# A change to a kernel

A Trainium2 kernel in Tile for eight cores. Each change is traced through the code before it is run; then its result is given, and at the end why.

## The inputs

From the reference program:

~~~python
D_MODEL = 1024
BATCH = 1
SEQ = 512
DEPTH = 1
EPS = 1e-5
GLA_HEADS = 4
GLA_DK = 128
GLA_DV = 256
GLA_RANK = 16
GLA_TAU = 16.0
GLA_CHUNK = 64
GLA_QK_DIM = GLA_HEADS * GLA_DK
GLA_V_DIM = GLA_HEADS * GLA_DV
SSD_DINNER = 2 * D_MODEL
SSD_HEADDIM = 64
SSD_HEADS = SSD_DINNER // SSD_HEADDIM
SSD_GROUPS = 4
SSD_HPG = SSD_HEADS // SSD_GROUPS
SSD_STATE = 128
SSD_CONV = 4
SSD_CONV_PAD = (1, 2)
SSD_CHUNK = 64
SSD_BC_DIM = SSD_GROUPS * SSD_STATE
SSD_CONV_DIM = SSD_DINNER + 2 * SSD_BC_DIM
N_EXPERTS = 32
TOP_K = 4
D_FF = D_MODEL
SWIGLU_LIMIT = 7.0
SWIGLU_ALPHA = 1.702
MOE_BLOCK = 128
IN_WIDTHS = (GLA_QK_DIM, GLA_QK_DIM, GLA_V_DIM, GLA_V_DIM, GLA_RANK, GLA_RANK,
             SSD_DINNER, SSD_CONV_DIM, 2 * SSD_HEADS, D_MODEL, D_MODEL)
D_IN_PROJ = sum(IN_WIDTHS)
kernel_name = 'hybrid_gla_ssd_moe_block'
_drawn_inputs = setup_float32
def setup_float32(seed: int = 0) -> dict:
    key = jax.random.key(0)
    ks = iter(jax.random.split(key, 32))
    nrm = lambda shape, scale: jax.random.normal(next(ks), shape, jnp.float32) * scale
    gain = lambda shape: 1.0 + nrm(shape, 0.02)
    L = DEPTH
    u = jax.random.uniform(next(ks), (2, L, SSD_HEADS), jnp.float32)
    dt0 = jnp.exp(u * (math.log(0.1) - math.log(0.001)) + math.log(0.001))
    dt_bias = dt0 + jnp.log(-jnp.expm1(-dt0))
    a_log = jnp.log(jax.random.uniform(next(ks), (2, L, SSD_HEADS), jnp.float32, 1.0, 16.0))
    return {
        'x': nrm((BATCH, SEQ, D_MODEL), 1.0),
        'norm_mix_g': gain((L, D_MODEL)),
        'w_in': nrm((L, D_MODEL, D_IN_PROJ), D_MODEL ** -0.5),
        'gla_fw2_f': nrm((L, GLA_RANK, GLA_QK_DIM), GLA_RANK ** -0.5),
        'gla_fb_f': nrm((L, GLA_QK_DIM), 0.1),
        'gla_fw2_b': nrm((L, GLA_RANK, GLA_QK_DIM), GLA_RANK ** -0.5),
        'gla_fb_b': nrm((L, GLA_QK_DIM), 0.1),
        'gla_norm_g': gain((L, GLA_DV)),
        'conv_w': nrm((L, SSD_CONV, SSD_CONV_DIM), SSD_CONV ** -0.5),
        'conv_b': nrm((L, SSD_CONV_DIM), 0.02),
        'dt_bias_f': dt_bias[0],
        'dt_bias_b': dt_bias[1],
        'a_log_f': a_log[0],
        'a_log_b': a_log[1],
        'ssd_d': 1.0 + nrm((L, SSD_HEADS), 0.1),
        'ssd_norm_g': gain((L, SSD_DINNER)),
        'w_up_gla': nrm((L, GLA_V_DIM, D_MODEL), GLA_V_DIM ** -0.5),
        'w_up_ssd': nrm((L, SSD_DINNER, D_MODEL), SSD_DINNER ** -0.5),
        'w_out': nrm((L, D_MODEL, D_MODEL), D_MODEL ** -0.5),
        'norm_ffn_g': gain((L, D_MODEL)),
        'w_router': nrm((L, D_MODEL, N_EXPERTS), D_MODEL ** -0.5),
        'b_router': nrm((L, N_EXPERTS), 0.01),
        'w1': nrm((L, N_EXPERTS, D_MODEL, 2 * D_FF), D_MODEL ** -0.5),
        'b1': nrm((L, N_EXPERTS, 2 * D_FF), 0.01),
        'w2': nrm((L, N_EXPERTS, D_FF, D_MODEL), D_FF ** -0.5),
        'b2': nrm((L, N_EXPERTS, D_MODEL), 0.01),
        'norm_final_g': gain((D_MODEL,)),
    }
def setup_float32(seed=0):
    import zlib
    import numpy as np
    out = dict(_drawn_inputs(seed))
    spreads = {}
    factors = {'gla_norm_g': 2.956, 'b1': 8.0, 'b2': 8.0, 'norm_final_g': 2.845}
    for name, (base, spread) in spreads.items():
        noise = np.random.default_rng([zlib.crc32(name.encode()), seed]).standard_normal(out[name].shape)
        drawn = base * np.exp(spread * noise) if base else spread * noise
        out[name] = jnp.asarray(drawn.astype(out[name].dtype))
    for name, factor in factors.items():
        out[name] = (out[name] * factor).astype(out[name].dtype)
    return out
def setup_inputs():
    return {k: jnp.asarray(v).astype(jnp.bfloat16) for k, v in setup_float32(0).items()}
~~~

## The kernel

This version passes the check below. Parts that the changes do not touch are left out, as marked.

~~~python
import numpy as np
import ml_dtypes
import concourse.bass as bass
from concourse import mybir
ACT = mybir.ActivationFunctionType
ALU = mybir.AluOpType
BF = mybir.dt.bfloat16
F32 = mybir.dt.float32
HF = mybir.dt.float16
EPS = 1e-5
EXT = 16384
CAP = 128
GROUPS = [list(range(8))]
C8 = ("core_a", "core_b", "hbm")
C4 = ("core_a", "core_b")
def input_shard_spec():
    return {
        "gla_fw2_f": (None, None, C4),
        "gla_fw2_b": (None, None, C4),
        "gla_fb_f": (None, C4),
        "gla_fb_b": (None, C4),
        "dt_bias_f": (None, C8),
# ... lines 23 to 62 left out
def kernel(tc, ins, outs):
# ... lines 64 to 75 left out
    with st:
        cp = st.enter_context(tc.sbuf_pool(name="cp", bufs=1))
        mixst = contextlib.ExitStack()
        ov = st.enter_context(tc.sbuf_pool(name="ov", bufs=1))
        ps = st.enter_context(tc.psum_pool(name="ps", bufs=8))
        def pst(shape=(128, 512), dt=F32):
            return ps.tile(list(shape), dt, tag="ps", name="ps")
        def after(later, earlier):
            tc.add_manual_dep(later.ins, earlier.ins.name, mybir.DependencyInfo(mybir.DependencyClass.NoSync, mybir.DependencyReason.DATA), reason="issue order")
        class Reg:
            def __init__(self, base, size):
                self.cur, self.end = base, base + size
            def tile(self, shape, dt, name, **kw):
                n = int(np.prod(shape[1:])) * (4 if dt == F32 else 2)
                o = self.cur
                self.cur = o + (n + 31) // 32 * 32
                assert self.cur <= self.end, (name, self.cur, self.end)
                return ov.tile(shape, dt, name=name, offset=o)
            def ring(self, shape, dt, name, bufs):
                return [self.tile(shape, dt, name + str(i)) for i in range(bufs)]
        SL = 16384
        def slot(i, n=1):
            return Reg(i * SL, n * SL)
        def chunk_src(e, nm):
            if nm == "c":
                w = ins["w2"][0, e].rearrange("(k p) (j c) -> j p k c", p=128, j=2)
                return [w[j] for j in range(2)]
            m = "ab".index(nm)
            w = ins["w1"][0, e].rearrange("(k p) (j m c) -> j m p k c", p=128, j=2, m=2)
            return [w[j, m] for j in range(2)]
        order = [(0, "a"), (0, "b"), (1, "a"), (0, "c"), (1, "b"), (2, "a"), (1, "c"), (2, "b"), (3, "a"), (2, "c"), (3, "b"), (3, "c")]
        wt = {}
        def load_chunk(i, sl, gate=None, halves=2):
            e, nm = order[i]
            t = slot(sl).tile([128, 8, 1024], BF, name="wc%d" % i)
            if gate is not None:
                g.tensor_copy(out=t[0:1, 0:1, 0:1024:512].rearrange("p k c -> p c k")[:, 0:halves], in_=gate[:, 0:halves])
            wt[e, nm] = t
            for j in range(halves):
                load_half(i, j)
        def load_half(i, j, gate=None, k0=0, k1=8):
            e, nm = order[i]
            t = wt[e, nm]
            if gate is not None:
                g.tensor_copy(out=t[0:1, k0 : k0 + 1, j * 512 : j * 512 + 1], in_=gate)
            nc.sync.dma_start(out=t[:, k0:k1, j * 512 : (j + 1) * 512], in_=chunk_src(e, nm)[j][:, k0:k1])
        cb = cp.tile([128, 2048], BF, name="cb")
        cf = cp.tile([128, 168], F32, name="cf")
        identh = cp.tile([128, 128], HF, name="identh")
        ncap = cp.tile([128, 1], F32, name="ncap")
        g.memset(ncap[:], -float(CAP))
        epsc = cp.tile([128, 1], F32, name="epsc")
        g.memset(epsc[:], EPS)
        rA = slot(2)
        x_sb = rA.tile([128, 4, 1024], BF, name="x_sb")
        xn = rA.tile([128, 4, 1024], HF, name="xn")
# ... lines 132 to 139 left out
        w_ld = rW.tile([128, 8, 40], BF, name="w_ld")
# ... lines 141 to 143 left out
        colb = cp.tile([128, 80], BF, name="colb")
        cols = cp.tile([128, 80], F32, name="cols")
        g.memset(colb[:], 0.0)
        cpos = [0]
        def col(src, n=1, parts=slice(0, 128), at=None):
            o = cpos[0] if at is None else at
            if at is None:
                cpos[0] += n
            g.dma_start(out=colb[parts, o : o + n], in_=src)
            return cols[:, o : o + n]
# ... lines 154 to 156 left out
        ss = ap.tile([128, 4], F32, name="ss")
        rstd = ap.tile([128, 4], F32, name="rstd")
        xnT = rX.tile([128, 8, 512], HF, name="xnT")
        junk = rW.tile([128, 1024], BF, name="junk")
        junk2 = rW.tile([128, 1024], BF, name="junk2")
# ... lines 162 to 188 left out
        fw2 = cp.tile([32, 2, 128], BF, name="fw2")
# ... lines 190 to 201 left out
        def load_w(name, off, n):
            t = rW.tile([128, 8, n], BF, name=name)
            nc.sync.dma_start(out=t[:], in_=win[0, :, bass.ds(off, n)].rearrange("(kt p) c -> p kt c", p=128))
            return t
# ... lines 206 to 215 left out
        after(v.tensor_copy(out=cols[:, 8:12], in_=colb[:, 8:12]), i_xt)
# ... lines 217 to 223 left out
        cbx = cp.tile([1, 256], BF, name="cbx")
# ... lines 225 to 234 left out
        wr_b = cp.tile([128, 8, 32], BF, name="wr_b")
        g.dma_start(out=wr_b[:], in_=ins["w_router"][0].rearrange("(k p) c -> p k c", p=128))
        br_bc = cp.tile([64, 32], BF, name="br_bc")
        g.dma_start(out=br_bc[:], in_=ins["b_router"][0:1, :].partition_broadcast(64))
        x_own = cp.tile([64, 1024], BF, name="x_own")
        for q in range(4):
            g.dma_start(out=x_own[q * 16 : (q + 1) * 16, :], in_=ins["x"][0, bass.ds(pid * 16 + q * 128, 16), :])
        b2_sb = cp.tile([32, 1024], BF, name="b2_sb")
        g.dma_start(out=b2_sb[:], in_=ins["b2"][0])
        g.tensor_copy(out=cols[:, c2:c3], in_=colb[:, c2:c3])
        gainh = cp.tile([128, 18], HF, name="gainh")
# ... lines 246 to 248 left out
        def projT(w, c0=0, n=128):
            p_ = pst()
            for k in range(8):
                pe.matmul(p_[0:n, :], lhsT=w[:, k, c0 : c0 + n], rhs=xnT[:, k, :], start=(k == 0), stop=(k == 7))
            return p_
        with tc.manual_schedule(engines={mybir.EngineType.PE}):
            p_ld = projT(w_ld, 0, 40)
            lrT = ap.tile([32, 512], HF, name="lrT")
            v.tensor_copy(out=lrT[:], in_=p_ld[0:32, :])
            R8 = slice(32, 40)
            ea = ap.tile([128, 1], F32, name="ea")
            s.activation(out=ea[R8, :], in_=dts[R8, 1:2], func=ACT.Exp)
            rw = rS.tile([128, 7, 512], F32, name="rw")
            LA, A_, B_, T1, T2, T3, DT = range(7)
            PC, T4 = T1, T2
            tinyc = ap.tile([128, 1], F32, name="tinyc")
            g.memset(tinyc[:], 1e-18)
            onec = ap.tile([128, 1], F32, name="onec")
            v.memset(onec[:], 1.0)
            def R(k):
                return rw[R8, k, :]
# ... lines 270 to 280 left out
            PA = ap.tile([128, 512], BF, name="PA")
            PB = ap.tile([128, 512], BF, name="PB")
# ... lines 283 to 293 left out
            rf = ap.tile([128, 12], F32, name="rf")
# ... lines 295 to 300 left out
            bd = ap.tile([128, 8, 4], F32, name="bd")
# ... lines 302 to 304 left out
            acts = []
            def silu2(dst, p_):
                th = th_r[thc[0] % 2]
                thc[0] += 1
                w = p_.shape[-1]
                acts.append(s.activation(out=th[:, 0:w], in_=p_, func=ACT.Tanh, scale=0.5))
                v.scalar_tensor_tensor(out=dst, in0=th[:, 0:w], scalar=1.0, in1=p_, op0=ALU.add, op1=ALU.mult)
            q_ps = projT(w_q)
            qT = ap.tile([128, 512], HF, name="qT")
            s.activation(out=qT[:], in_=q_ps[:], func=ACT.Copy, scale=128.0 ** -0.5)
            k_ps = projT(w_k)
            kT = ap.tile([128, 512], HF, name="kT")
            v.tensor_copy(out=kT[:], in_=k_ps[:])
            gw = rX.tile([128, 4, 512], F32, name="gw")
            bc_ = ap.tile([128, 2, 2, 8], F32, name="bc_")
# ... lines 320 to 339 left out
            xp = ap.tile([128, 4, 516], HF, name="xp")
            dg = ap.tile([128, 4, 4, 128], BF, name="dg")
# ... lines 342 to 356 left out
            v_sb = ap.tile([128, 4, 128], HF, name="v_sb")
            v.tensor_copy(out=v_sb[:].rearrange("p t c -> p (t c)"), in_=v_ps[:])
            pl = cp.tile([128, 4, 512], HF, name="pl")
# ... lines 360 to 365 left out
            onesf = ap.tile([128, 128], F32, name="onesf")
            v.memset(onesf[:], 1.0)
            pe.matmul(p_r[:, 0:32], lhsT=onesf[R8, :], rhs=bd[R8].rearrange("p r i -> p (r i)"), start=True, stop=True)
            arefB = ap.tile([128, 8, 4], F32, name="arefB")
# ... lines 370 to 375 left out
            alT = ap.tile([128, 4, 8], F32, name="alT")
            beT = ap.tile([128, 4, 4, 8], F32, name="beT")
# ... lines 378 to 389 left out
            zs = ap.tile([128, 4, 256], HF, name="zs")
# ... lines 391 to 397 left out
            w_us = [slot(3 + i).tile([128, 8, 1024], BF, name="w_us%d" % i) for i in range(2)]
            w_ug = slot(5).tile([128, 8, 1024], BF, name="w_ug")
            w_o = slot(6).tile([128, 8, 1024], BF, name="w_o")
# ... lines 401 to 407 left out
            BC = ap.tile([128, 2, 512], HF, name="BC")
            xb_ = ap.tile([128, 512], F32, name="xb_")
# ... lines 410 to 415 left out
            xs2 = ap.tile([128, 4, 256], HF, name="xs2")
# ... lines 417 to 440 left out
            CBs = ap.tile([128, 4, 512], HF, name="CBs")
# ... lines 442 to 448 left out
            ld = ap.tile([128, 2, 512], F32, name="ld")
            rG = Reg(ap.cur, 10752)
            qd = ap.tile([128, 2, 512], BF, name="qd")
            kd = ap.tile([128, 2, 512], BF, name="kd")
            qo = ap.tile([128, 2, 3, 128], HF, name="qo")
            ko = ap.tile([128, 2, 768], HF, name="ko")
            kofs = {}
            for d in range(2):
                L = cum[d]
# ... lines 458 to 465 left out
                for n in range(3):
                    I = n + 1 if d == 0 else n
# ... lines 468 to 477 left out
            xbt = ap.tile([128, 2, 6, 256], BF, name="xbt")
            xofs = {}
            for d in range(2):
                off = 0
                for n in range(3):
                    I = n + 1 if d == 0 else n
# ... lines 484 to 493 left out
            Dx = ap.tile([128, 4, 4, 64], BF, name="Dx")
            dbf = ap.tile([128, 4], F32, name="dbf")
# ... lines 496 to 498 left out
            Wd = rC.tile([128, 4, 512], BF, name="Wd")
# ... lines 500 to 504 left out
            y2h = rC.tile([128, 4, 256], HF, name="y2h")
# ... lines 506 to 529 left out
            xoT = cp.tile([128, 512], BF, name="xoT")
# ... lines 531 to 534 left out
            b1r = cp.tile([64, 128], BF, name="b1r")
            g.dma_start(out=b1r[:], in_=ins["b1"][0].rearrange("e (f p) -> (e f) p", p=128))
            b1c = cp.tile([128, 4, 16], F32, name="b1c")
# ... lines 538 to 541 left out
            wr = cp.tile([128, 8, 32], F32, name="wr")
            after(v.tensor_tensor(out=wr[:], in0=wr_b[:], in1=gfn.unsqueeze(2).to_broadcast([128, 8, 32]), op=ALU.mult), i_dt)
            yT = cp.tile([128, 2, 512], HF, name="yT")
# ... lines 545 to 552 left out
            yx = cp.tile([128, 8, 2, 64], HF, name="yx")
            plx = cp.tile([128, 8, 4, 64], HF, name="plx")
            a2a = dict(rearrange="R P (q S p) -> S P R (q p)", sizes=dict(q=4, p=16))
            with tc.manual_schedule(engines={mybir.EngineType.Pool}), tc.collective(replica_groups=GROUPS, shared_outs=[yx[:], plx[:]], sems=3) as cc:
# ... lines 557 to 559 left out
                nc.sync.dma_start(out=w_o[:, 6:8, :], in_=ins["w_out"][0].rearrange("(k p) c -> p k c", p=128)[:, 6:8, :])
                cc.wait_inc(cc.sems[0], inc, acquire=[yx[:]])
                cc.wait_inc(cc.sems[1], inc2, acquire=[plx[:, :, 0:3, :]])
                sqy = Wd[:, 0:2, :].rearrange("p a b -> p (a b)")
                yxf = yx[:].rearrange("p r c t -> p (r c t)")
                i_sa = s.activation(out=sqy[:, 0:512], in_=yxf[:, 0:512], func=ACT.Square)
                i_sv = v.tensor_tensor(out=sqy[:, 512:1024], in0=yxf[:, 512:1024], in1=yxf[:, 512:1024], op=ALU.mult)
                S_sb = ap.tile([128, 4, 512], HF, name="S_sb")
                df = [pst(), pst()]
                for d in range(2):
                    for I in range(4):
                        bl = slice(I * 128, (I + 1) * 128)
                        pe.matmul(df[d][:, bl], lhsT=kd[:, d, bl], rhs=qd[:, d, bl], start=True, stop=True)
                dm = ap.tile([128, 2, 512], HF, name="dm")
                for d, m in ((0, maskf), (1, maskb)):
                    v.tensor_tensor(out=r4(dm[:, d]), in0=r4(df[d][:]), in1=m.unsqueeze(1).to_broadcast([128, 4, 128]), op=ALU.mult)
                for J in range(4):
                    p_ = pst()
                    for I in range(4):
                        bl = slice(I * 128, (I + 1) * 128)
                        if I == J:
                            continue
                        d = 0 if I > J else 1
                        n = I - 1 if d == 0 else I
                        o = kofs[d, I] + J * 128
                        pe.matmul(p_[:, bl], lhsT=ko[:, d, o : o + 128], rhs=qo[:, d, n, :], start=True, stop=True)
                    if J > 0:
                        s.copy(out=S_sb[:, J, 0 : J * 128], in_=p_[:, 0 : J * 128])
                    if J < 3:
                        v.tensor_copy(out=S_sb[:, J, (J + 1) * 128 :], in_=p_[:, (J + 1) * 128 :])
                    bl = slice(J * 128, (J + 1) * 128)
                    v.tensor_tensor(out=S_sb[:, J, bl], in0=dm[:, 0, bl], in1=dm[:, 1, bl], op=ALU.add)
                o_ps = pst()
                for J in range(4):
                    pe.matmul(o_ps[:], lhsT=v_sb[:, J, :], rhs=S_sb[:, J, :], start=(J == 0), stop=(J == 3))
                for c0 in range(0, 512, 256):
                    i_oc = (s.copy if c0 else v.tensor_copy)(out=pl[:, 3, c0 : c0 + 256], in_=o_ps[:, c0 : c0 + 256])
                    after(i_oc, i_sa if c0 else i_sv)
                    if c0 == 0:
                        i_ov = i_oc
                inc3 = cc.remote_dma_broadcast_einops(plx[:, :, 3, :], pl[:, 3, :], remote_sem=cc.sems[2], **a2a)
                load_chunk(3, 7, gate=pl[0:1, 3, 0:2].unsqueeze(2))
                cc.wait_inc(cc.sems[2], inc3, acquire=[plx[:, :, 3, :]])
        bp = Reg(8 * SL, 3 * SL + EXT)
        bq = Reg(10 * SL, SL + EXT)
        def norm_rst(sq, n, scale, name):
            p_ = pst()
            for i in range(n):
                m_ = pe.matmul(p_[:, 0:256], lhsT=ones, rhs=sq[:, :, i, :], start=(i == 0), stop=(i == n - 1))
            r_ = rG.tile([128, 256], F32, name=name)
            rh = rG.tile([128, 256], HF, name=name + "h")
            i_ = s.activation(out=r_[:], in_=p_[:, 0:256], func=ACT.Ln, scale=scale, bias=epsc[:, 0:1])
            after(i_, i_pl)
            s.activation(out=rh[:], in_=r_[:], func=ACT.Exp, scale=-0.5)
            return rh, m_
        i_pl = s.preload_act_table_set("natural_log_exp_and_others")
        for a_ in acts + [i_es, i_tn, i_cb]:
            after(i_pl, a_)
        rsy, _ = norm_rst(sqy.rearrange("p (g h t) -> p g h t", g=4, h=4), 4, 0.25 / 512, "rsy")
        yg = bq.tile([128, 16, 64], HF, name="yg")
        yg16 = bq.tile([128, 16, 64], HF, name="yg16")
        i_yg = v.tensor_tensor(out=yg[:], in0=yx[:].rearrange("p r c t -> p (r c) t"), in1=sngh.unsqueeze(2).to_broadcast([128, 16, 64]), op=ALU.mult)
        after(i_yg, i_ov)
        v.tensor_tensor(out=yg16[:].rearrange("p (g h) t -> p g h t", h=4), in0=yg[:].rearrange("p (g h) t -> p g h t", h=4), in1=rsy[:].rearrange("p (g t) -> p g t", g=4).unsqueeze(2).to_broadcast([128, 4, 4, 64]), op=ALU.mult)
        pp = [pst(), pst()]
        prev = None
        for kh in range(2):
            for m in range(8):
                for k in range(8):
                    i_ = pe.matmul(pp[kh][:, m * 64 : (m + 1) * 64], lhsT=w_us[kh][:, k, m * 128 : (m + 1) * 128], rhs=yg16[:, kh * 8 + k, :], start=(k == 0), stop=(k == 7))
                    if prev is not None:
                        after(i_, prev)
            prev = i_
            if kh == 0:
                sqo = rG.tile([128, 512], BF, name="sqo")
                o_in = plx[:, :, 3, :]
                g8 = lambda a: a.rearrange("p (r t) -> p r t", r=8)
                s.activation(out=g8(sqo[:]), in_=o_in, func=ACT.Square)
                rso, i_so = norm_rst(sqo[:].rearrange("p (g h t) -> p g h t", g=4, h=2), 2, 1.0 / 256, "rso")
                after(i_so, prev)
                prev = i_so
        og = rG.tile([128, 8, 64], HF, name="og")
        og16 = rG.tile([128, 8, 64], HF, name="og16")
# ... lines 643 to 649 left out
        m1 = bq.tile([128, 8, 64], HF, name="m1")
        m2 = bq.tile([128, 8, 64], HF, name="m2")
        m3 = bq.tile([128, 8, 64], HF, name="m3")
        mx = bp.tile([128, 8, 64], HF, name="mx")
        v.scalar_tensor_tensor(out=m2[:], in0=plx[:, :, 1, :], scalar=1.0, in1=g8(pp[0][:]), op0=ALU.add, op1=ALU.mult)
        v.scalar_tensor_tensor(out=m3[:], in0=plx[:, :, 1, :], scalar=1.0, in1=g8(pp[1][:]), op0=ALU.add, op1=ALU.mult)
        g.tensor_tensor(out=m2[:], in0=m2[:], in1=m3[:], op=ALU.add)
        for mh in range(2):
            mb = slice(mh * 4, mh * 4 + 4)
            v.scalar_tensor_tensor(out=m1[:, mb], in0=plx[:, mb, 0, :], scalar=1.0, in1=pg[mh][:, 0:256].rearrange("p (r t) -> p r t", r=4), op0=ALU.add, op1=ALU.mult)
            v.tensor_tensor(out=mx[:, mb], in0=m1[:, mb], in1=m2[:, mb], op=ALU.add)
        load_chunk(4, 3, gate=yg16[0:1, 0:2, 0:1])
        load_chunk(5, 4, halves=0)
        load_half(5, 0, gate=og16[0:1, 0:1, 0:1], k1=4)
        gfin_bc = bp.tile([64, 1024], BF, name="gfin_bc")
        p_h = [pst(), pst()]
        hT = bq.tile([128, 8, 64], F32, name="hT")
        hTf = hT[:].rearrange("p k t -> p (k t)")
        sqh = bq.tile([128, 8, 64], BF, name="sqh")
        for m in range(8):
            for k in range(8):
                pe.matmul(p_h[m // 4][:, (m % 4) * 64 : (m % 4) * 64 + 64], lhsT=w_o[:, k, m * 128 : (m + 1) * 128], rhs=mx[:, k, :], start=(k == 0), stop=(k == 7))
        for mh in range(2):
            fb = slice(mh * 256, mh * 256 + 256)
            v.scalar_tensor_tensor(out=hTf[:, fb], in0=p_h[mh][:, 0:256], scalar=0.5, in1=xoT[:, fb], op0=ALU.mult, op1=ALU.add)
            s.activation(out=sqh[:].rearrange("p k t -> p (k t)")[:, fb], in_=hTf[:, fb], func=ACT.Square)
        p_l = pst()
        p_t = [pst(), pst()]
# ... lines 678 to 680 left out
        for k in range(8):
            j_ = pe.matmul(p_l[0:64, 32:33], lhsT=sqh[:, k, :], rhs=ones[:, 0:1], start=(k == 0), stop=(k == 7))
            after(j_, i_)
        for k in range(8):
            after(pe.transpose(p_t[k // 4][0:64, (k % 4) * 128 : (k % 4) * 128 + 128], hT[:, k, :], identf), j_)
        hs = bp.tile([64, 8], F32, name="hs")
        s.activation(out=hs[:, 0:1], in_=p_l[0:64, 32:33], func=ACT.Ln, scale=1.0 / 1024, bias=epsc[0:64, 0:1])
        s.activation(out=hs[:, 1:2], in_=hs[:, 0:1], func=ACT.Exp, scale=-0.5)
        lg = bq.tile([64, 32], F32, name="lg")
        v.scalar_tensor_tensor(out=lg[:], in0=p_l[0:64, 0:32], scalar=hs[:, 1:2], in1=br_bc[:], op0=ALU.mult, op1=ALU.add)
        m8 = bp.tile([64, 8], F32, name="m8")
        v.max(out=m8[:], in_=lg[:])
        nmx = bp.tile([64, 1], F32, name="nmx")
        v.tensor_scalar(out=nmx[:], in0=m8[:, 0:1], scalar1=-1.0, scalar2=None, op0=ALU.mult)
        el = bq.tile([64, 32], F32, name="el")
        i_el = s.activation(out=el[:], in_=lg[:], func=ACT.Exp, bias=nmx[:, 0:1])
        v.scalar_tensor_tensor(out=el[:], in0=lg[:], scalar=m8[:, 3:4], in1=el[:], op0=ALU.is_ge, op1=ALU.mult, accum_out=hs[:, 2:3])
        v.reciprocal(out=hs[:, 3:4], in_=hs[:, 2:3])
        payg = bp.tile([64, 32], HF, name="payg")
        i_pg = v.tensor_scalar(out=payg[:], in0=el[:], scalar1=hs[:, 3:4], scalar2=None, op0=ALU.mult)
        pay = bp.tile([64, 1024], HF, name="pay")
        i_p0 = s.activation(out=pay[:, 0:512], in_=p_t[0][0:64, :], func=ACT.Copy, scale=hs[:, 1:2])
        i_p1 = v.tensor_scalar(out=pay[:, 512:1024], in0=p_t[1][0:64, :], scalar1=hs[:, 1:2], scalar2=None, op0=ALU.mult)
        after(i_p1, i_pg)
        ev = bp.tile([128, 4, 1024], HF, name="ev")
        eg = bp.tile([128, 4, 32], HF, name="eg")
        with tc.manual_schedule(engines={mybir.EngineType.Pool}):
            with tc.collective(replica_groups=GROUPS, shared_outs=[ev[:], eg[:]], sems=3) as cc:
                pat = dict(repeat="R (q p) f -> S (R p) q f", sizes=dict(q=4))
                inc0 = cc.remote_dma_broadcast_einops(ev[:, :, 0:512], pay[:, 0:512], remote_sem=cc.sems[0], **pat)
                inc1 = cc.remote_dma_broadcast_einops(eg[:], payg[:], remote_sem=cc.sems[1], **pat)
                inc2 = cc.remote_dma_broadcast_einops(ev[:, :, 512:1024], pay[:, 512:1024], remote_sem=cc.sems[2], **pat)
                load_half(5, 0, gate=pay[0:1, 512:513].unsqueeze(1), k0=4)
                load_half(5, 1, gate=pay[0:1, 512:513].unsqueeze(1))
                load_chunk(6, 5, gate=pay[0:1, 512:514].unsqueeze(2))
                load_chunk(7, 6, gate=pay[0:1, 512:514].unsqueeze(2))
                cc.wait_inc(cc.sems[1], inc1, acquire=[eg[:]])
                cc.wait_inc(cc.sems[0], inc0, acquire=[ev[:, :, 0:512]])
                cc.wait_inc(cc.sems[2], inc2, acquire=[ev[:, :, 512:1024]])
        p_ = pst((128, 512), HF)
        pe.transpose(p_[0:32, 0:64], payg[:], identh[0:64, 0:64])
        gT = bp.tile([32, 64], HF, name="gT")
        s.copy(out=gT[:], in_=p_[0:32, 0:64])
        h = bp.tile([64, 1024], F32, name="h")
        for n in range(2):
            s.copy(out=h[:, n * 512 : (n + 1) * 512], in_=p_t[n][0:64, :])
        Gl = bp.tile([128, 4, 4], HF, name="Gl")
        v.tensor_copy(out=Gl[:], in_=eg[:, :, bass.ds(pidv * 4, 4)])
        M = bp.tile([128, 4, 4], HF, name="M")
        v.tensor_scalar(out=M[:], in0=Gl[:], scalar1=0.0, scalar2=None, op0=ALU.is_gt)
        p_p = pst()
        Mf = M[:].rearrange("p q e -> p (q e)")
        pe.matmul(p_p[:, 0:16], lhsT=upper, rhs=Mf, start=True, stop=False)
        for q in range(3):
            pe.matmul(p_p[:, (q + 1) * 4 : 16], lhsT=ones, rhs=M[:, q : q + 1, :].to_broadcast([128, 3 - q, 4]), start=False, stop=(q == 2))
        pm = bp.tile([128, 16], F32, name="pm")
        v.scalar_tensor_tensor(out=pm[:], in0=p_p[:, 0:16], scalar=1.0, in1=Mf, op0=ALU.add, op1=ALU.mult)
        P = bp.tile([128, 4, 4, 128], BF, name="P")
        xg = bp.tile([128, 8, 512], BF, name="xg")
        gs = bp.tile([128, 4], F32, name="gs")
        PT = bp.tile([128, 4, 512], BF, name="PT")
        act_r = bp.ring([128, 8, 128], BF, "act", 2)
        gt_r = bp.ring([128, 512], BF, "gt", 2)
        ln_r = bp.ring([128, 512], BF, "ln", 2)
        tht_r = bp.ring([128, 512], HF, "tht", 2)
        Yg = bp.tile([128, 4, 1024], HF, name="Yg")
        yt = [t[:, 0, :].rearrange("p (c s) -> p c s", s=128) for t in (pl, yT)]
# ... lines 748 to 755 left out
        cnt4 = bp.tile([128, 4], mybir.dt.int32, name="cnt4")
        v.tensor_scalar(out=cnt4[:], in0=p_n[:, 0:4], scalar1=1.0, scalar2=float(CAP), op0=ALU.max, op1=ALU.min)
        def build_P(e, dep=None):
            for q in range(4):
                i_ = v.tensor_scalar(out=P[:, q, e, :], in0=iota1, scalar1=pm[:, q * 4 + e : q * 4 + e + 1], scalar2=None, op0=ALU.is_equal)
                if dep is not None:
                    after(i_, dep)
        regs = {}
        ET = mybir.EngineType
        eng_t = {pe: ET.PE, v: ET.DVE, s: ET.Activation}
        def load_lengths(eng, e, dep=None):
            ld_, n = nc.values_load_multi_w_load_instructions(
                cnt4[0:1, e : e + 1], engines=[eng_t[eng]], min_val=1, max_val=CAP, skip_runtime_bounds_check_because="cnt4 is clamped to 1 .. CAP where it is made"
            )
            if dep is not None:
                after(ld_[0], dep)
            r = eng.shape_register(e)
            regs[eng, e] = (r, eng.move_shape([r], [[(1, n[0])]]))
        def sh(eng, e, a):
            return a.shape_from_register(regs[eng, e][0])
        def gather(e, dyn=True):
            p_x = [pst(), pst()]
            last = {}
            for k in range(8):
                for q in range(4):
                    o_, i_ = p_x[k // 4][:, (k % 4) * 128 : (k % 4) * 128 + 128], P[:, q, e, :]
                    m_ = pe.matmul(sh(pe, e, o_) if dyn else o_, lhsT=ev[:, q, k * 128 : (k + 1) * 128], rhs=sh(pe, e, i_) if dyn else i_, start=(q == 0), stop=(q == 3))
                    if dyn:
                        after(m_, regs[pe, e][1])
            last[pe] = m_
            se = slice(e * 128, (e + 1) * 128)
            for k in range(8):
                o_, i_ = xg[:, k, se], p_x[k // 4][:, (k % 4) * 128 : (k % 4) * 128 + 128]
                eng = v if k < 4 else s
                if dyn:
                    o_, i_ = sh(eng, e, o_), sh(eng, e, i_)
                if k < 4:
                    m_ = v.tensor_scalar(out=o_, in0=i_, scalar1=gfn[:, k : k + 1], scalar2=None, op0=ALU.mult)
                else:
                    m_ = s.activation(out=o_, in_=i_, func=ACT.Copy, scale=gfn[:, k : k + 1])
                if dyn:
                    after(m_, regs[eng, e][1])
                last[eng] = m_
            return last
        def gates():
            p_g = pst()
            for e in range(4):
                for q in range(4):
                    pe.matmul(p_g[:, e : e + 1], lhsT=P[:, q, e, :], rhs=Gl[:, q, e : e + 1], start=(q == 0), stop=(q == 3))
            v.tensor_scalar(out=gs[:], in0=p_g[:, 0:4], scalar1=-0.5, scalar2=None, op0=ALU.mult)
        def transpose_P(e):
            p_ = pst((128, 512), BF)
            for q in range(4):
                pe.transpose(p_[:, q * 128 : (q + 1) * 128], P[:, q, e, :], ident)
            s.copy(out=PT[:, e, :], in_=p_[:])
        def first(e, m, w, dyn):
            act = act_r[e % 2]
            def sd(eng, a):
                return a.shape_from_register(regs[eng, e][0]) if dyn else a
            def order_(i, eng):
                if dyn:
                    after(i, regs[eng, e][1])
            pgt, pln = pst(), pst()
            for j, p_ in ((0, pgt), (1, pln)):
                for f in range(4):
                    c = j * 512 + f * 128
                    for k in range(8):
                        order_(pe.matmul(sd(pe, p_[:, f * 128 : (f + 1) * 128]), lhsT=w[:, k, c : c + 128], rhs=sd(pe, xg[:, k, e * 128 : (e + 1) * 128]), start=(k == 0), stop=(k == 7)), pe)
            gt, ln, th = gt_r[m], ln_r[m], tht_r[m]
            for f in range(4):
                fb = slice(f * 128, (f + 1) * 128)
                order_(v.tensor_scalar(out=sd(v, gt[:, fb]), in0=sd(v, pgt[:, fb]), scalar1=b1c[:, e, m * 4 + f : m * 4 + f + 1], scalar2=7.0, op0=ALU.add, op1=ALU.min), v)
            s.activation(out=th[:], in_=gt[:], func=ACT.Tanh, scale=0.851)
            for f in range(4):
                fb = slice(f * 128, (f + 1) * 128)
                order_(s.activation(out=sd(s, ln[:, fb]), in_=sd(s, pln[:, fb]), func=ACT.Relu, scale=-1.0, bias=b1c[:, e, 8 + m * 4 + f : 9 + m * 4 + f]), s)
            v.tensor_scalar(out=ln[:], in0=ln[:], scalar1=14.0, scalar2=-8.0, op0=ALU.min, op1=ALU.add)
            v.tensor_tensor(out=gt[:], in0=gt[:], in1=ln[:], op=ALU.mult)
            v.scalar_tensor_tensor(out=act[:, m * 4 : m * 4 + 4, :].rearrange("p f s -> p (f s)"), in0=th[:], scalar=1.0, in1=gt[:], op0=ALU.add, op1=ALU.mult)
        def second(e, wc, ns=(0, 1)):
            for n in ns:
                p_ = pst()
                for f in range(8):
                    pe.matmul(p_[:], lhsT=act_r[e % 2][:, f, :], rhs=wc[:, f, n * 512 : (n + 1) * 512], start=(f == 0), stop=(f == 7))
                s.activation(out=Yg[:, e, n * 512 : (n + 1) * 512], in_=p_[:], func=ACT.Copy, scale=gs[:, e : e + 1])
        def second_T(e, wc, ns=(0, 1)):
            act = act_r[e % 2]
            p_y = {n: pst() for n in ns}
            for n in ns:
                for c in range(4):
                    for f in range(8):
                        after(pe.matmul(sh(pe, e, p_y[n][:, c * 128 : (c + 1) * 128]), lhsT=wc[:, f, n * 512 + c * 128 : n * 512 + (c + 1) * 128], rhs=sh(pe, e, act[:, f, :]), start=(f == 0), stop=(f == 7)), regs[pe, e][1])
            for n in ns:
                for c in range(4):
                    src, dst = p_y[n][:, c * 128 : (c + 1) * 128], yt[n][:, c, :]
                    if n == 0 or len(ns) == 1:
                        after(v.tensor_copy(out=sh(v, e, dst), in_=sh(v, e, src)), regs[v, e][1])
                    else:
                        after(s.activation(out=sh(s, e, dst), in_=sh(s, e, src), func=ACT.Copy), regs[s, e][1])
        def second_back(e, ns=(0, 1)):
            for n in ns:
                p_ = pst((128, 512), HF)
                for c in range(4):
                    pe.transpose(p_[:, c * 128 : (c + 1) * 128], yt[n][:, c, :], identh[:])
                if n == 0:
                    s.activation(out=Yg[:, e, 0:512], in_=p_[:], func=ACT.Copy, scale=gs[:, e : e + 1])
                else:
                    v.tensor_scalar(out=Yg[:, e, 512:1024], in0=p_[:], scalar1=gs[:, e : e + 1], scalar2=None, op0=ALU.mult)
        def combine(p_, n, q, es):
            for e in es:
                pe.matmul(p_[:], lhsT=PT[:, e, q * 128 : (q + 1) * 128], rhs=Yg[:, e, n * 512 : (n + 1) * 512], start=(e == 0), stop=(e == 3))
            return p_
        Ma = bq.tile([128, 4, 32], HF, name="Ma")
        g.tensor_scalar(out=Ma[:], in0=eg[:], scalar1=0.0, scalar2=None, op0=ALU.is_gt)
        p_c = pst()
        for q in range(4):
            pe.matmul(p_c[:, 0:32], lhsT=ones, rhs=Ma[:, q, :], start=(q == 0), stop=(q == 3))
        cnt = bp.tile([128, 33], F32, name="cnt")
        cnti = bp.tile([128, 2], mybir.dt.int32, name="cnti")
        s.activation(out=cnt[:, 0:32], in_=p_c[:, 0:32], func=ACT.Relu, bias=ncap[:, 0:1], accum_out=cnt[:, 32:33])
        s.copy(out=cnti[:, 0:1], in_=cnt[:, 32:33])
        build_P(0)
        w_ = lambda e, nm: wt[e, nm]
        h2 = h
        tail = Reg(3 * SL, 3 * SL)
        part = [tail.tile([128, 4, 512], HF, "part%d" % n) for n in range(2)]
        rv = [tail.tile([64, 512], HF, "rv%d" % n) for n in range(2)]
        fin = [tail.tile([64, 512], F32, "fin%d" % n) for n in range(2)]
        fg = [tail.tile([64, 512], F32, "fg%d" % n) for n in range(2)]
        fo = [tail.tile([64, 512], BF, "fo%d" % n) for n in range(2)]
        jk = [tail.tile([64, 512], BF, "jkk%d" % n) for n in range(2)]
        fall = [tail.tile([128, 4, 512], BF, "fall%d" % n) for n in range(2)]
        def put(n, q, p_):
            if q % 2 == 0:
                return v.tensor_copy(out=part[n][:, q, :], in_=p_[:])
            return s.copy(out=part[n][:, q, :], in_=p_[:])
        with tc.manual_schedule(engines={mybir.EngineType.PE}):
            load_lengths(pe, 0)
            load_lengths(v, 0)
            load_lengths(s, 0)
            i_g0 = gather(0)
            first(0, 0, w_(0, "a"), True)
            load_chunk(8, 0)
            nc.sync.dma_start(out=gfin_bc[:], in_=ins["norm_final_g"][:].rearrange("(o d) -> o d", o=1).partition_broadcast(64))
            build_P(1, i_g0[v])
            for eng in (pe, v, s):
                load_lengths(eng, 1, i_g0[eng])
            gather(1)
            for e in (2, 3):
                build_P(e, i_g0[v])
            first(0, 1, w_(0, "b"), True)
            load_chunk(9, 1)
            gates()
            first(1, 0, w_(1, "a"), True)
            load_chunk(10, 2)
            transpose_P(0)
# ... lines 912 to 915 left out
            load_chunk(11, 7)
            first(1, 1, w_(1, "b"), True)
            second_back(0)
            first(2, 0, w_(2, "a"), True)
            transpose_P(1)
            for eng in (pe, v, s):
                load_lengths(eng, 3, i_g0[eng])
            gather(3)
            second_T(1, w_(1, "c"))
            first(2, 1, w_(2, "b"), True)
            second_back(1)
            transpose_P(2)
            transpose_P(3)
            for n in range(2):
                nb = slice(n * 512, (n + 1) * 512)
                p_ = pst()
                pe.matmul(p_[0:64, :], lhsT=gT[:], rhs=b2_sb[:, nb], start=True, stop=True)
                v.tensor_tensor(out=h2[:, nb], in0=p_[0:64, :], in1=h[:, nb], op=ALU.add)
            first(3, 0, w_(3, "a"), True)
            second_T(2, w_(2, "c"))
            acc = [(0, q, combine(pst(), 0, q, (0, 1))) for q in range(4)]
            second_back(2)
            first(3, 1, w_(3, "b"), True)
            for n, q, p_ in acc:
                combine(p_, n, q, (2,))
            acc1 = [(1, q, combine(pst(), 1, q, (0, 1, 2))) for q in range(2)]
            second_T(3, w_(3, "c"), (0,))
            second_T(3, w_(3, "c"), (1,))
            second_back(3, (0,))
            acc1 += [(1, q, combine(pst(), 1, q, (0, 1, 2))) for q in (2,)]
            for n, q, p_ in acc:
                put(n, q, combine(p_, n, q, (3,)))
            second_back(3, (1,))
            acc1 += [(1, q, combine(pst(), 1, q, (0, 1, 2))) for q in (3,)]
            for n, q, p_ in acc1:
                put(n, q, combine(p_, n, q, (3,)))
        def reduce_scatter(dst, src, n):
            with tc.collective(replica_groups=GROUPS, shared_ins=[src[:]], shared_outs=[dst[:]], sems=1, stream=n) as cc:
                inc = cc.remote_dma_broadcast_einops(dst[:], src[:], remote_sem=cc.sems[0], reduce="R (S p) q f -> S (q p) f", op=ALU.add, sizes=dict(q=4))
                cc.wait_inc(cc.sems[0], inc, acquire=[dst[:]])
        for n in range(2):
            reduce_scatter(rv[n], part[n], n)
        nover = nc.values_load(cnti[0:1, 0:1], min_val=0, max_val=2048)
        ow = [slot(i).tile([128, 8, 1024], BF, name="ow%d" % i) for i in range(3)]
        rvo = [tail.tile([64, 512], HF, "rvo%d" % n) for n in range(2)]
        parto = [tail.tile([128, 4, 512], HF, "parto%d" % n) for n in range(2)]
        with tc.If(nover > 0):
            for n in range(2):
                g.memset(parto[n][:], 0.0)
            with tc.For_i(0, 512 // CAP - 1):
                v.tensor_scalar(out=pm[:], in0=pm[:], scalar1=float(CAP), scalar2=None, op0=ALU.subtract)
                for e in range(4):
                    build_P(e)
                gates()
                for e in range(4):
                    transpose_P(e)
                    for nm, t in zip("abc", ow):
                        for j, src in enumerate(chunk_src(e, nm)):
                            nc.sync.dma_start(out=t[:, :, j * 512 : (j + 1) * 512], in_=src)
                    gather(e, False)
                    for m in range(2):
                        first(e, m, ow[m], False)
                    second(e, ow[2])
                for n in range(2):
                    for q in range(4):
                        p_ = combine(pst(), n, q, range(4))
                        v.tensor_tensor(out=parto[n][:, q, :], in0=parto[n][:, q, :], in1=p_[:], op=ALU.add)
            for n in range(2):
                nb = slice(n * 512, (n + 1) * 512)
                reduce_scatter(rvo[n], parto[n], n)
                v.tensor_tensor(out=h2[:, nb], in0=rvo[n][:], in1=h2[:, nb], op=ALU.add)
        for n in range(2):
            nb = slice(n * 512, (n + 1) * 512)
            v.tensor_tensor(out=fin[n][:], in0=rv[n][:], in1=h2[:, nb], op=ALU.add)
            i_jk = s.activation(out=jk[n][:], in_=fin[n][:], func=ACT.Square, accum_out=hs[:, 4 + n : 5 + n])
            if n == 0:
                i_pl2 = s.preload_act_table_set("natural_log_exp_and_others")
                after(i_pl2, i_jk)
                v.tensor_scalar(out=hs[:, 6:7], in0=hs[:, 4:5], scalar1=1.0 / 1024, scalar2=EPS, op0=ALU.mult, op1=ALU.add)
            else:
                after(s.activation(out=hs[:, 7:8], in_=hs[:, 5:6], func=ACT.Ln, scale=1.0 / 1024, bias=hs[:, 6:7]), i_pl2)
                s.activation(out=hs[:, 6:7], in_=hs[:, 7:8], func=ACT.Exp, scale=-0.5)
            v.tensor_tensor(out=fg[n][:], in0=fin[n][:], in1=gfin_bc[:, nb], op=ALU.mult)
        v.tensor_scalar(out=fo[0][:], in0=fg[0][:], scalar1=hs[:, 6:7], scalar2=None, op0=ALU.mult)
        s.activation(out=fo[1][:], in_=fg[1][:], func=ACT.Copy, scale=hs[:, 6:7])
        with tc.collective(replica_groups=GROUPS, shared_outs=[fall[0][:], fall[1][:]], sems=2) as cc:
            incs = [cc.remote_dma_broadcast_einops(fall[n][:], fo[n][:], remote_sem=cc.sems[n], repeat="R (q p) f -> S (R p) q f", sizes=dict(q=4)) for n in range(2)]
            for n in range(2):
                cc.wait_inc(cc.sems[n], incs[n], acquire=[fall[n][:]])
        for n in range(2):
            for q2 in range(2):
                (nc.sync if q2 == 0 else nc.scalar).dma_start(
                    out=out[0, q2 * 256 : (q2 + 1) * 256, n * 512 : (n + 1) * 512].rearrange("(q p) f -> p q f", p=128),
                    in_=fall[n][:, q2 * 2 : q2 * 2 + 2, :],
                )
~~~

## The check

Each version is built for the chip and then run in the instruction-level simulator with its race detector on. The run must end, and the outputs must be finite and agree with the reference within bounds. A version can fail by a data race, a semaphore race, a deadlock, NaN or inf, wrong values, a read of memory that it has not written, or a refusal by the build. The simulator fills memory that was never written with NaN and refuses most reads of bytes that still belong to an earlier tile. Tile gives a tile its slot at its first write; tiles of one tag take their slots in the order in which the code first writes them, while other ready work may be reordered; a deadlock over slots is found when the kernel is built.

## Change 1, to the kernel above

~~~diff
--- before.py
+++ after.py
@@ -661,7 +661,10 @@
         load_chunk(4, 3, gate=yg16[0:1, 0:2, 0:1])
         load_chunk(5, 4, halves=0)
         load_half(5, 0, gate=og16[0:1, 0:1, 0:1], k1=4)
-        gfin_bc = bp.tile([64, 1024], BF, name="gfin_bc")
+        gfin = bp.tile([128, 256], BF, name="gfin")
+        hr = bp.tile([128, 2, 256], F32, name="hr")
+        fold = bp.tile([128, 128], F32, name="fold")
+        hs2 = bp.tile([128, 6], F32, name="hs2")
         p_h = [pst(), pst()]
         hT = bq.tile([128, 8, 64], F32, name="hT")
         hTf = hT[:].rearrange("p k t -> p (k t)")
@@ -878,17 +881,18 @@
         w_ = lambda e, nm: wt[e, nm]
         h2 = h
         tail = Reg(3 * SL, 3 * SL)
-        part = [tail.tile([128, 4, 512], HF, "part%d" % n) for n in range(2)]
-        rv = [tail.tile([64, 512], HF, "rv%d" % n) for n in range(2)]
-        fin = [tail.tile([64, 512], F32, "fin%d" % n) for n in range(2)]
-        fg = [tail.tile([64, 512], F32, "fg%d" % n) for n in range(2)]
-        fo = [tail.tile([64, 512], BF, "fo%d" % n) for n in range(2)]
-        jk = [tail.tile([64, 512], BF, "jkk%d" % n) for n in range(2)]
-        fall = [tail.tile([128, 4, 512], BF, "fall%d" % n) for n in range(2)]
+        part = [tail.tile([128, 2, 1024], HF, "part%d" % j) for j in range(2)]
+        rv = [tail.tile([128, 256], HF, "rv%d" % j) for j in range(2)]
+        fin = [tail.tile([128, 256], F32, "fin%d" % j) for j in range(2)]
+        fg = [tail.tile([128, 256], F32, "fg%d" % j) for j in range(2)]
+        fo = [tail.tile([128, 256], BF, "fo%d" % j) for j in range(2)]
+        jk = [tail.tile([128, 256], BF, "jkk%d" % j) for j in range(2)]
+        fall = [tail.tile([128, 2, 1024], BF, "fall%d" % j) for j in range(2)]
         def put(n, q, p_):
+            dst = part[q // 2][:, q % 2, n * 512 : (n + 1) * 512]
             if q % 2 == 0:
-                return v.tensor_copy(out=part[n][:, q, :], in_=p_[:])
-            return s.copy(out=part[n][:, q, :], in_=p_[:])
+                return v.tensor_copy(out=dst, in_=p_[:])
+            return s.copy(out=dst, in_=p_[:])
         with tc.manual_schedule(engines={mybir.EngineType.PE}):
             load_lengths(pe, 0)
             load_lengths(v, 0)
@@ -896,7 +900,14 @@
             i_g0 = gather(0)
             first(0, 0, w_(0, "a"), True)
             load_chunk(8, 0)
-            nc.sync.dma_start(out=gfin_bc[:], in_=ins["norm_final_g"][:].rearrange("(o d) -> o d", o=1).partition_broadcast(64))
+            for c in range(8):
+                nc.sync.dma_start(out=gfin[c * 16 : (c + 1) * 16, :], in_=ins["norm_final_g"][c % 4 * 256 : (c % 4 + 1) * 256].rearrange("(o d) -> o d", o=1).partition_broadcast(16))
+            f4, i4 = (t.rearrange("k (q c p) -> k q c p", q=2, c=4) for t in (fold[:], identh[:]))
+            g.tensor_tensor(out=f4[:, :, 0, :], in0=i4[:, :, 0, :], in1=i4[:, :, 1, :], op=ALU.add)
+            g.tensor_tensor(out=f4[:, :, 1, :], in0=i4[:, :, 2, :], in1=i4[:, :, 3, :], op=ALU.add)
+            g.tensor_tensor(out=f4[:, :, 0, :], in0=f4[:, :, 0, :], in1=f4[:, :, 1, :], op=ALU.add)
+            for c in range(1, 4):
+                g.tensor_copy(out=f4[:, :, c, :], in_=f4[:, :, 0, :])
             build_P(1, i_g0[v])
             for eng in (pe, v, s):
                 load_lengths(eng, 1, i_g0[eng])
@@ -931,34 +942,39 @@
                 p_ = pst()
                 pe.matmul(p_[0:64, :], lhsT=gT[:], rhs=b2_sb[:, nb], start=True, stop=True)
                 v.tensor_tensor(out=h2[:, nb], in0=p_[0:64, :], in1=h[:, nb], op=ALU.add)
+            for j in range(2):
+                for c in range(8):
+                    q = j * 2 + c // 4
+                    nc.sync.dma_start(out=hr[c * 16 : (c + 1) * 16, j, :], in_=h2[q * 16 : (q + 1) * 16, c % 4 * 256 : (c % 4 + 1) * 256])
             first(3, 0, w_(3, "a"), True)
             second_T(2, w_(2, "c"))
-            acc = [(0, q, combine(pst(), 0, q, (0, 1))) for q in range(4)]
+            p_nq = {(n, q): combine(pst(), n, q, (0, 1)) for n in range(2) for q in range(2)}
             second_back(2)
             first(3, 1, w_(3, "b"), True)
-            for n, q, p_ in acc:
-                combine(p_, n, q, (2,))
-            acc1 = [(1, q, combine(pst(), 1, q, (0, 1, 2))) for q in range(2)]
+            for n, q in ((0, 0), (0, 1), (1, 0), (1, 1)):
+                combine(p_nq[n, q], n, q, (2,))
+            p_nq[0, 2] = combine(pst(), 0, 2, (0, 1, 2))
             second_T(3, w_(3, "c"), (0,))
+            p_nq[1, 2] = combine(pst(), 1, 2, (0, 1, 2))
+            second_back(3, (0,))
             second_T(3, w_(3, "c"), (1,))
-            second_back(3, (0,))
-            acc1 += [(1, q, combine(pst(), 1, q, (0, 1, 2))) for q in (2,)]
-            for n, q, p_ in acc:
-                put(n, q, combine(p_, n, q, (3,)))
+            for q in range(2):
+                put(0, q, combine(p_nq[0, q], 0, q, (3,)))
+            p_nq[0, 3] = combine(pst(), 0, 3, (0, 1, 2))
             second_back(3, (1,))
-            acc1 += [(1, q, combine(pst(), 1, q, (0, 1, 2))) for q in (3,)]
-            for n, q, p_ in acc1:
-                put(n, q, combine(p_, n, q, (3,)))
-        def reduce_scatter(dst, src, n):
-            with tc.collective(replica_groups=GROUPS, shared_ins=[src[:]], shared_outs=[dst[:]], sems=1, stream=n) as cc:
-                inc = cc.remote_dma_broadcast_einops(dst[:], src[:], remote_sem=cc.sems[0], reduce="R (S p) q f -> S (q p) f", op=ALU.add, sizes=dict(q=4))
+            p_nq[1, 3] = combine(pst(), 1, 3, (0, 1, 2))
+            for n, q in ((1, 0), (1, 1), (0, 2), (0, 3), (1, 2), (1, 3)):
+                put(n, q, combine(p_nq[n, q], n, q, (3,)))
+        def reduce_scatter(dst, src, j):
+            with tc.collective(replica_groups=GROUPS, shared_ins=[src[:]], shared_outs=[dst[:]], sems=1, stream=j) as cc:
+                inc = cc.remote_dma_broadcast_einops(dst[:], src[:], remote_sem=cc.sems[0], reduce="R (S p) q (c f) -> S (q c p) f", op=ALU.add, sizes=dict(q=2, c=4))
                 cc.wait_inc(cc.sems[0], inc, acquire=[dst[:]])
-        for n in range(2):
-            reduce_scatter(rv[n], part[n], n)
+        for j in range(2):
+            reduce_scatter(rv[j], part[j], j)
         nover = nc.values_load(cnti[0:1, 0:1], min_val=0, max_val=2048)
         ow = [slot(i).tile([128, 8, 1024], BF, name="ow%d" % i) for i in range(3)]
-        rvo = [tail.tile([64, 512], HF, "rvo%d" % n) for n in range(2)]
-        parto = [tail.tile([128, 4, 512], HF, "parto%d" % n) for n in range(2)]
+        rvo = [tail.tile([128, 256], HF, "rvo%d" % j) for j in range(2)]
+        parto = [tail.tile([128, 2, 1024], HF, "parto%d" % j) for j in range(2)]
         with tc.If(nover > 0):
             for n in range(2):
                 g.memset(parto[n][:], 0.0)
@@ -979,32 +995,26 @@
                 for n in range(2):
                     for q in range(4):
                         p_ = combine(pst(), n, q, range(4))
-                        v.tensor_tensor(out=parto[n][:, q, :], in0=parto[n][:, q, :], in1=p_[:], op=ALU.add)
-            for n in range(2):
-                nb = slice(n * 512, (n + 1) * 512)
-                reduce_scatter(rvo[n], parto[n], n)
-                v.tensor_tensor(out=h2[:, nb], in0=rvo[n][:], in1=h2[:, nb], op=ALU.add)
-        for n in range(2):
-            nb = slice(n * 512, (n + 1) * 512)
-            v.tensor_tensor(out=fin[n][:], in0=rv[n][:], in1=h2[:, nb], op=ALU.add)
-            i_jk = s.activation(out=jk[n][:], in_=fin[n][:], func=ACT.Square, accum_out=hs[:, 4 + n : 5 + n])
-            if n == 0:
-                i_pl2 = s.preload_act_table_set("natural_log_exp_and_others")
-                after(i_pl2, i_jk)
-                v.tensor_scalar(out=hs[:, 6:7], in0=hs[:, 4:5], scalar1=1.0 / 1024, scalar2=EPS, op0=ALU.mult, op1=ALU.add)
-            else:
-                after(s.activation(out=hs[:, 7:8], in_=hs[:, 5:6], func=ACT.Ln, scale=1.0 / 1024, bias=hs[:, 6:7]), i_pl2)
-                s.activation(out=hs[:, 6:7], in_=hs[:, 7:8], func=ACT.Exp, scale=-0.5)
-            v.tensor_tensor(out=fg[n][:], in0=fin[n][:], in1=gfin_bc[:, nb], op=ALU.mult)
-        v.tensor_scalar(out=fo[0][:], in0=fg[0][:], scalar1=hs[:, 6:7], scalar2=None, op0=ALU.mult)
-        s.activation(out=fo[1][:], in_=fg[1][:], func=ACT.Copy, scale=hs[:, 6:7])
+                        dst = parto[q // 2][:, q % 2, n * 512 : (n + 1) * 512]
+                        v.tensor_tensor(out=dst, in0=dst, in1=p_[:], op=ALU.add)
+            for j in range(2):
+                reduce_scatter(rvo[j], parto[j], j)
+                v.tensor_tensor(out=hr[:, j, :], in0=rvo[j][:], in1=hr[:, j, :], op=ALU.add)
+        s.preload_act_table_set("natural_log_exp_and_others")
         with tc.collective(replica_groups=GROUPS, shared_outs=[fall[0][:], fall[1][:]], sems=2) as cc:
-            incs = [cc.remote_dma_broadcast_einops(fall[n][:], fo[n][:], remote_sem=cc.sems[n], repeat="R (q p) f -> S (R p) q f", sizes=dict(q=4)) for n in range(2)]
-            for n in range(2):
-                cc.wait_inc(cc.sems[n], incs[n], acquire=[fall[n][:]])
-        for n in range(2):
-            for q2 in range(2):
-                (nc.sync if q2 == 0 else nc.scalar).dma_start(
-                    out=out[0, q2 * 256 : (q2 + 1) * 256, n * 512 : (n + 1) * 512].rearrange("(q p) f -> p q f", p=128),
-                    in_=fall[n][:, q2 * 2 : q2 * 2 + 2, :],
-                )
+            incs = []
+            for j in range(2):
+                v.tensor_tensor(out=fin[j][:], in0=rv[j][:], in1=hr[:, j, :], op=ALU.add)
+                s.activation(out=jk[j][:], in_=fin[j][:], func=ACT.Square, accum_out=hs2[:, j : j + 1])
+                v.tensor_tensor(out=fg[j][:], in0=fin[j][:], in1=gfin[:], op=ALU.mult)
+                p_ = pst()
+                pe.matmul(p_[:, 0:1], lhsT=fold[:], rhs=hs2[:, j : j + 1], start=True, stop=True)
+                s.activation(out=hs2[:, 2 + j : 3 + j], in_=p_[:, 0:1], func=ACT.Ln, scale=1.0 / 1024, bias=epsc[:, 0:1])
+                s.activation(out=hs2[:, 4 + j : 5 + j], in_=hs2[:, 2 + j : 3 + j], func=ACT.Exp, scale=-0.5)
+                v.tensor_scalar(out=fo[j][:], in0=fg[j][:], scalar1=hs2[:, 4 + j : 5 + j], scalar2=None, op0=ALU.mult)
+                incs.append(cc.remote_dma_broadcast_einops(fall[j][:], fo[j][:], remote_sem=cc.sems[j], repeat="R (q c p) f -> S (R p) q (c f)", sizes=dict(q=2, c=4)))
+            for j in range(2):
+                cc.wait_inc(cc.sems[j], incs[j], acquire=[fall[j][:]])
+        for j in range(2):
+            for q in range(2):
+                (nc.sync if q == 0 else nc.scalar).dma_start(out=out[0, j * 256 + q * 128 : j * 256 + (q + 1) * 128, :], in_=fall[j][:, q, :])
~~~

### Trace

1. The hunks in order.
 - Hunk 1: in `bp`, `gfin_bc` (2048 bytes) gives way to `gfin`, `hr`, `fold` and `hs2`, so every later `bp` tile moves.
 - Hunk 2: the `tail` tiles become 128-partition token-half tiles, and `put` indexes `part[q // 2]`.
 - Hunk 3: eight `gfin` DMAs, and Pool builds `fold`.
 - Hunk 4: sixteen DMAs fill `hr` from `h2`; the `combine` order on tag `ps` changes; `reduce_scatter` gets a new pattern.
 - Hunk 5: the overflow branch uses `hr`; the final norm moves inside the last collective, with a `fold` matmul; the stores change.

2. Token mapping. `part[j]` is [128, 2, 1024], and `"R (S p) q (c f) -> S (q c p) f"` with q=2, c=4 gives p=16, f=256, so destination row is q·64+c·16+p. For `hr`, c=0, j=0 copies h2 rows 0–15, columns 0–255, to rows 0–15. c=5, j=1 has q=3 and copies h2 rows 48–63, columns 256–511, to rows 80–95, which is local q=1, c=1. The last, c=7, j=1, fills rows 112–127 with columns 768–1023. `gfin` uses `c % 4` in the same way. The two layouts match.

3. Fold. f4[:, :, 0] first receives blocks 0+1, f4[:, :, 1] receives 2+3, then their sum goes to block 0 and is copied to 1–3. Column (q,c,p) therefore has ones on every row with the same q and p, and `pe.matmul(p_[:, 0:1], lhsT=fold[:], ...)` sums the four column quarters. All 128 columns are written before the read. Pool touches only SBUF here, and fp32 operands reach TensorE as `onesf` does. Ln reads PSUM on ScalarE, which the PSUM page allows.

4. Could eight `ps` buffers run out? Four `p_nq` are held after `second_T(2)`; `second_back(2)` and `first(3, 1)` add at most two at a time beyond reusable ones, making 6. `p_nq[0, 2]` makes 5 held; `second_T(3, ..., (0,))` makes 6 until v copies it. `p_nq[1, 2]` makes 6 held, and the next transposes and `second_T` tile fit in two more. The puts for (0,0) and (0,1) free two, and (0,3), (1,3) return to 6. The peak is 8, so the PSUM order has no cycle.

5. Are the combine inputs ready? n=0, e=3 is first used after `second_back(3, (0,))`; n=1, e=3 only after `second_back(3, (1,))`. Each group has its own bank, starts at e==0 and stops at e==3. This closes.

6. Tail space: 8192+1024+2048+2048+1024+1024+8192+1024+8192 = 32768 bytes, under 49152. `fall` reaches into slot 4, whose (2,"a") weights were last read by `first(2, 0, ...)`. This closes.

7. The `bp` shift. New bytes are 512+2048+512+32 = 3104, against 2048, so later tiles move by 1056. `bp = Reg(8 * SL, 3 * SL + EXT)` and `bq = Reg(10 * SL, SL + EXT)` overlap: bq byte 0 is bp byte 32768. Offsets must be formed.
 - bq: yg 0–2048, yg16 –4096, m1/m2/m3 –7168, hT –9216, sqh –10240, lg –10368, el –10496, Ma 10496–10752. In bp coordinates Ma is 43264–43520.
 - bp before: mx and gfin_bc 3072, hs/m8/nmx 3168, payg 3232, pay 5280, ev 13472, eg 13728, gT 13856, h 17952, Gl/M/pm 18080, P 22176, xg 30368, gs 30400, PT 34496, act 38592, gt 40640, ln 42688, tht 44736.
 - bp after: gt 39648–41696, ln0 41696–42720, ln1 42720–43744, tht 43744–45792.
 Before, Ma lay under tht0 (42688–43712). After, Ma lies wholly inside ln1.

8. Does that overlap matter? `tht` is harmless: its first write `s.activation(out=th[:], in_=gt[:], ...)` is whole and comes after Ma is consumed. `ln` differs: the Relu writes `sd(s, ln[:, fb])`, only the register-given number of columns, and `v.tensor_scalar(out=ln[:], in0=ln[:], ...)` then reads all 512. The rest must hold written data in ln's own tile. No printed line initialises `ln_r`, yet `first(0, 0)` and `first(0, 1)` precede the second gap (912 to 915). The passing version needs that initialisation, and the only gap between the ring's creation and first use is lines 748 to 755. Those lines are not printed, so this is an inference from the printed full-width read.

9. Consequence. Those lines stand before `Ma = bq.tile(...)` and its `g.tensor_scalar`, so ln1 owns 42720–43744 when Ma first needs 43264–43520. Ma's first write needs ln1 released, which follows ln1's last access in `first(3, 1, ...)`. Could that finish first? `p_c` reads Ma and takes a `ps` tile; the gather, `pgt` and `pln` tiles are later tiles of that tag and are first written in code order. So Ma waits for ln1, ln1 for `first`, `first` for p_c's turn, and p_c for Ma: a cycle at the build. Could Ma go first? The initialisation stands before Ma's first write in the code, so ln1 is the earlier one; it also needs neither `eg` nor the collective, while Ma needs `eg` after `wait_inc`. Were the slot handed over instead, the later full read of `ln[:]` would meet bytes owned by Ma.

10. Remaining places. Other bq tiles under the shifted PT, act, gt and ln (yg to el) were last read before these are written. The end of `bp` is 53152+1056 = 54208 plus whatever 748 to 755 add, against 65536. `hs2` columns are each written before being read. `"R (q c p) f -> S (R p) q (c f)"` puts token R·16+p of block q on one row, and the four stores cover rows 0–511. The preload is unordered, but the ScalarE page says the back end places a load before each activation that needs one. In the overflow branch `parto` is zeroed before the adds, and `hr` is complete.

11. Weighing. Mapping, fold, PSUM count and stores hold. The fault is Ma landing inside ln1 through the 1056-byte shift; it rests on an initialisation of `ln_r` that the printed reads require but no printed line shows. The forecast is a slot deadlock found at the build, with a refused read of another tile's bytes as the lesser alternative.

Verdict before the run: it deadlocks (chance of passing: 30 in 100).

### Result

The version deadlocked.

~~~text
concourse.bass_interp.DeadlockException: Deadlock detected!
Tile wc8_1569 (needed by I-1570, InstDMACopy from kernel.py::121) is waiting for a slot of tag 'offset=0 bytes=16384 bufs=1 align_bytes=32' of pool 'ov' (bufs=1); all of that tag's slots are held by wc0_248.
Tile wc9_1736 (needed by I-1737, InstDMACopy from kernel.py::121) is waiting for a slot of tag 'offset=16384 bytes=16384 bufs=1 align_bytes=32' of pool 'ov' (bufs=1); all of that tag's slots are held by wc1_252.
Tile wc10_1835 (needed by I-1836, InstDMACopy from kernel.py::121) is waiting for a slot of tag 'offset=32768 bytes=16384 bufs=1 align_bytes=32' of pool 'ov' (bufs=1); all of that tag's slots are held by wc2_255.
Tile wc11_1978 (needed by I-1979, InstDMACopy from kernel.py::121) is waiting for a slot of tag 'offset=114688 bytes=16384 bufs=1 align_bytes=32' of pool 'ov' (bufs=1); all of that tag's slots are held by wc3_961.
Tile Ma_1400 (needed by I-1401, InstTensorScalarPtr from kernel.py::872) is waiting for a slot of tag 'offset=174336 bytes=256 bufs=1 align_bytes=32' of pool 'ov' (bufs=1); live tiles on the bytes of that tag's free slots: ln1_1383.
Tile fall0_1427 (needed by I-3850, InstRemoteDMABroadcastHostgenTriggerAnt from kernel.py::1004) is waiting for a slot of tag 'offset=64512 bytes=4096 bufs=1 align_bytes=32' of pool 'ov' (bufs=1); live tiles on the bytes of that tag's free slots: wc4_1203, wc5_1207.
Tile fall1_1428 (needed by I-3850, InstRemoteDMABroadcastHostgenTriggerAnt from kernel.py::1004) is waiting for a slot of tag 'offset=68608 bytes=4096 bufs=1 align_bytes=32' of pool 'ov' (bufs=1); live tiles on the bytes of that tag's free slots: wc5_1207.
If the tiles on a line above must be live at the same time, raise bufs= for their tag or give some of them another tag.
If tiles on the same bytes must be live at the same time, give one of them other bytes, for example with offset= or a larger ring window.
[cut]
~~~

## Trying a fix

Steps 7 to 9 found it: offset 174336 is `Ma`, byte 43264 of `bp`, and `ln1_1383` holds it after the 1056-byte shift. The `wc` and `fall` lines follow from that block. A repair must restore every old offset, so only the 2048-byte `hr` may replace `gfin_bc`.

~~~diff
--- before.py
+++ after.py
@@ -662,8 +662,5 @@
         load_chunk(5, 4, halves=0)
         load_half(5, 0, gate=og16[0:1, 0:1, 0:1], k1=4)
-        gfin = bp.tile([128, 256], BF, name="gfin")
         hr = bp.tile([128, 2, 256], F32, name="hr")
-        fold = bp.tile([128, 128], F32, name="fold")
-        hs2 = bp.tile([128, 6], F32, name="hs2")
         p_h = [pst(), pst()]
         hT = bq.tile([128, 8, 64], F32, name="hT")
@@ -876,4 +873,7 @@
         cnt = bp.tile([128, 33], F32, name="cnt")
         cnti = bp.tile([128, 2], mybir.dt.int32, name="cnti")
+        gfin = bp.tile([128, 256], BF, name="gfin")
+        fold = bp.tile([128, 128], F32, name="fold")
+        hs2 = bp.tile([128, 6], F32, name="hs2")
         s.activation(out=cnt[:, 0:32], in_=p_c[:, 0:32], func=ACT.Relu, bias=ncap[:, 0:1], accum_out=cnt[:, 32:33])
         s.copy(out=cnti[:, 0:1], in_=cnt[:, 32:33])
~~~

`hr` fills exactly the bytes of `gfin_bc`, so `ln1` ends at 42688 of `bp` and `Ma` lies under `tht0` again. `gfin`, `fold` and `hs2` follow `cnti`, above all of `Ma`, and are first used later. The end stays 54208 plus any left-out tiles, below 65536. The risk is a fault that the deadlock hid, in the new collective patterns or the norm inside the last collective; the count of `ps` slots closes. Chance of passing: 80 in 100.

The patched version passed the check.

The run confirms that giving `ln1` its old bytes back, clear of `Ma`, which never moved, ends the block; the patched version was not run on a chip. The patch cures the fault, keeps all of the change and adds no order. "A repair must restore every old offset" says too much: `Ma` only has to stay off the bytes of a live tile whose last use waits for `Ma`.

## Why change 1 failed

A tile that is still live keeps its bytes, so a tile placed over them waits for its last use. The message shows that rule. Here that last use can never come, because the uses of `ln1` in `first` stand behind `p_c`, which reads `Ma`. Before the change `Ma` lay under `tht0`, whose first write comes after `Ma` has been read. That order, and not disjoint bytes, protected the overlap of `bp` and `bq`.

The build stops while the instructions are being ordered, so no program exists and nothing reaches a chip.

The trace in hindsight. The forecast was right, and steps 7 to 9 decided it. One detail of step 9 is false: "ln1's last access in `first(3, 1, ...)`". The overflow loop's `first(e, m, ow[m], False)` uses `ln_r[1]` later, so the release comes later still; the cycle stands. Steps 8 and 9 inferred the initialisation of `ln_r` from left-out lines 748 to 755; the message shows `ln1` live while `Ma` waits, which settles that doubt in effect, though not the line. The patched version leaves the token mapping, the fold arithmetic and the PSUM order alone, and it passed.

To carry over. When a change adds or resizes tiles early in a bump-allocated region that overlaps another, recompute every later offset and check each shared byte range for a tile that is already live when its neighbour is first written and whose last use waits for that neighbour.
